# A change to a kernel

A Trainium2 kernel in Tile for eight cores. Each change is traced through the code before it is run; then its result is given, and at the end why.

## The inputs

From the reference program:

~~~python
D_MODEL = 1024
BATCH = 1
SEQ = 512
DEPTH = 2
RW_HEADS = 8
RW_HEAD_DIM = 64
RW_WIDTH = RW_HEADS * RW_HEAD_DIM
RW_DECAY_RANK = 64
RW_ICLR_RANK = 64
RW_GATE_RANK = 160
RW_GN_EPS = 64e-5
RW_PROJ = 3 * RW_WIDTH + RW_DECAY_RANK + RW_ICLR_RANK + RW_GATE_RANK
SC_WIDTH = 512
SC_CONV = 3
SC_PROJ = 3 * SC_WIDTH
AB_PROJ = RW_PROJ + SC_PROJ
AB_OUT_IN = RW_WIDTH + SC_WIDTH
DIL_PATTERNS = ((128, 1), (512, 4), (2048, 16))
N_GROUPS = 3
DIL_HEADS = 8
DIL_HEAD_DIM = 64
DIL_WIDTH = DIL_HEADS * DIL_HEAD_DIM
DIL_PROJ = N_GROUPS * 3 * DIL_WIDTH
BLOCK = 128
N_BUCKETS = 32
MAX_DISTANCE = 2048
D_FF = 4 * D_MODEL
N_EVEN = (DEPTH + 1) // 2
N_ODD = DEPTH // 2
DEEPNORM_ALPHA = (2 * DEPTH) ** 0.25
DEEPNORM_BETA = (8 * DEPTH) ** -0.25
LN_EPS = 1e-5
kernel_name = 'hybrid_rwkv7_shortconv_dilated_attn_trunk'
_drawn_inputs = setup_float32
def setup_float32(seed: int = 0) -> dict:
    key = jax.random.key(0)
    ks = iter(jax.random.split(key, 32))
    D = D_MODEL
    def nrm(shape, s):
        return s * jax.random.normal(next(ks), shape, jnp.float32)
    return {
        'x': nrm((BATCH, SEQ, D), 1.0),
        'c': nrm((BATCH, D), 1.0),
        'ada_w': nrm((DEPTH, D, 6 * D), 0.1 * D ** -0.5),
        'ada_b': nrm((DEPTH, 6 * D), 0.01),
        'ln_g': 1.0 + nrm((DEPTH, 2, D), 0.02),
        'ln_b': nrm((DEPTH, 2, D), 0.02),
        'ab_w_in': nrm((N_EVEN, D, AB_PROJ), D ** -0.5),
        'rw_mu': jax.random.uniform(next(ks), (N_EVEN, RW_PROJ), jnp.float32),
        'rw_w0': -2.0 + nrm((N_EVEN, RW_WIDTH), 1.0),
        'rw_w_up': nrm((N_EVEN, RW_DECAY_RANK, RW_WIDTH), RW_DECAY_RANK ** -0.5),
        'rw_a0': nrm((N_EVEN, RW_WIDTH), 0.5),
        'rw_a_up': nrm((N_EVEN, RW_ICLR_RANK, RW_WIDTH), RW_ICLR_RANK ** -0.5),
        'rw_g_up': nrm((N_EVEN, RW_GATE_RANK, RW_WIDTH), RW_GATE_RANK ** -0.5),
        'rw_k_k': 0.85 + nrm((N_EVEN, RW_WIDTH), 0.05),
        'rw_k_a': 1.0 + nrm((N_EVEN, RW_WIDTH), 0.05),
        'rw_r_k': nrm((N_EVEN, RW_HEADS, RW_HEAD_DIM), 0.1),
        'rw_lnx_g': 1.0 + nrm((N_EVEN, RW_WIDTH), 0.02),
        'rw_lnx_b': nrm((N_EVEN, RW_WIDTH), 0.02),
        'sc_conv_w': nrm((N_EVEN, SC_CONV, SC_WIDTH), SC_CONV ** -0.5),
        'ab_w_out': nrm((N_EVEN, AB_OUT_IN, D), DEEPNORM_BETA * AB_OUT_IN ** -0.5),
        'dil_w_qkv': nrm((N_ODD, D, DIL_PROJ), D ** -0.5),
        'dil_w_out': nrm((N_ODD, DIL_WIDTH, D), DEEPNORM_BETA * DIL_WIDTH ** -0.5),
        'rel_bias': nrm((N_BUCKETS, N_GROUPS * DIL_HEADS), 0.5),
        'mlp_w1': nrm((DEPTH, D, D_FF), D ** -0.5),
        'mlp_w2': nrm((DEPTH, D_FF, D), DEEPNORM_BETA * D_FF ** -0.5),
    }
def setup_float32(seed=0):
    import zlib
    import numpy as np
    out = dict(_drawn_inputs(seed))
    spreads = {}
    factors = {'ada_b': 4.023,
     'rw_w_up': 4.352,
     'rw_k_k': 123.112,
     'rw_k_a': 6.986,
     'rw_lnx_g': 77.726,
     'rw_lnx_b': 79.554}
    for name, (base, spread) in spreads.items():
        noise = np.random.default_rng([zlib.crc32(name.encode()), seed]).standard_normal(out[name].shape)
        drawn = base * np.exp(spread * noise) if base else spread * noise
        out[name] = jnp.asarray(drawn.astype(out[name].dtype))
    for name, factor in factors.items():
        out[name] = (out[name] * factor).astype(out[name].dtype)
    return out
def setup_inputs():
    return {k: jnp.asarray(v).astype(jnp.bfloat16) for k, v in setup_float32(0).items()}
~~~

## The kernel

This version passes the check below. Parts that the changes do not touch are left out, as marked.

~~~python
import math
from contextlib import ExitStack
import numpy as np
import ml_dtypes
import concourse.bass as bass
from concourse import mybir
from concourse.kernels.custom_comms.mesh import tile_mesh_allgather_device, tile_mesh_alltoall_device
F32 = mybir.dt.float32
BF = mybir.dt.bfloat16
U16 = mybir.dt.uint16
ALU = mybir.AluOpType
ACT = mybir.ActivationFunctionType
AX = mybir.AxisListType
GROUPS = [list(range(8))]
W8 = ("core_a", "core_b", "hbm")
ALPHA = 4.0 ** 0.25
LN_EPS = 1e-5
GN_EPS = 64e-5
NEG = -1.0e30
CDEC = math.exp(-0.5) / 2.0
SPANS = ((128, 1), (128, 4), (128, 16))
def input_shard_spec():
# ... lines 23 to 39 left out
def _bucket(dist):
    exact = 16
    d = np.maximum(dist, 1).astype(np.float32)
    logd = np.log(d / np.float32(exact)) / np.float32(math.log(2048 / exact))
    large = np.minimum(exact + (logd * np.float32(exact)).astype(np.int32), 31)
    return np.where(dist < exact, dist, large)
# ... lines 46 to 65 left out
def kernel(tc, ins, outs):
    nc = tc.nc
    PE, V, S, G, SY = nc.tensor, nc.vector, nc.scalar, nc.gpsimd, nc.sync
# ... lines 69 to 82 left out
    hv = nc.dram_tensor("hvec", [3, 512], BF, kind="Internal")
    with ExitStack() as stack:
        sb = stack.enter_context(tc.sbuf_pool(name="sb", bufs=1))
        psp = stack.enter_context(tc.psum_pool(name="psp", bufs=8))
        phase = ExitStack()
        pool = [phase.enter_context(tc.sbuf_pool(name="rw", bufs=1))]
        def T(shape, dt, name, tag=None, bufs=None):
            return pool[0].tile(shape, dt, name=name, tag=tag or name, bufs=bufs)
        def P(shape, dt, name):
            return sb.tile(shape, dt, name=name)
        def PS(name, dt=F32):
            return psp.tile([128, 512 if dt == F32 else 1024], dt, name=name, tag="ps")
        def mm(out, lhsT, rhs, start=True, stop=True):
            return PE.matmul(out, lhsT, rhs, start=start, stop=stop, skip_group_check=True)
        flip = [0]
        def ev(out, in_):
            flip[0] ^= 1
            if flip[0]:
                S.copy(out, in_)
            else:
                V.tensor_copy(out, in_)
        ENG = mybir.EngineType
        sched = tc.manual_schedule(engines={ENG.PE, ENG.Activation, ENG.DVE, ENG.SP})
        sched.__enter__()
        win = ins["ab_w_in"][0].rearrange("(k p) n -> p k n", p=128)
        rmu = ins["rw_mu"]
        ccol = T([128, 1], BF, "ccol")
        SY.dma_start(out=ccol[:], in_=ins["c"][0].rearrange("(p a) -> p a", a=1))
        cb = P([128, 448], BF, "cb")
        S.dma_start(out=cb[:, 0:128], in_=c_bf[:, 0:128])
        ident, anti = cb[:, 0:128], cb[:, 128:256]
        bdones, bdC = cb[:, 256:384], cb[:, 384:448]
        ada1 = T([128, 2048], BF, "ada1")
        SY.dma_start(out=ada1[:], in_=ins["ada_w"][0, :, 0:2048])
        adab_r = T([96, 128], BF, "adab_r")
        SY.dma_start(out=adab_r[:], in_=ins["ada_b"][:, :].flatten().rearrange("(a p) -> a p", p=128))
        xn = T([128, 4, 1024], BF, "xn")
        for a in range(4):
            SY.dma_start(out=xn[:, a, :], in_=ins["x"][0, a * 128:(a + 1) * 128, :])
        S.preload_act_table_set("exp_and_others")
        vrow = T([16, 128], BF, "vrow")
        G.memset(vrow[:], 0.0)
        def dup(row, src):
            return (
                row.rearrange("a (b p) -> a b p", b=2),
                src.unsqueeze(1).to_broadcast([1, 2, 64]),
            )
        G.dma_start(out=vrow[3:5, :], in_=rmu[0, 1536:1792].rearrange("(a p) -> a p", p=128))
# ... lines 131 to 155 left out
        csg = T([128, 1], F32, "csg")
        V.tensor_scalar(csg[:], cth[:], 0.5, 0.5, ALU.mult, ALU.add)
        cT = P([128, 1], BF, "cT")
        V.tensor_mul(cT[:], csg[:], ccol[:])
        def gemv(w, n, p, o_):
            for m in range(n):
                mm(p[:, o_ + m:o_ + m + 1], w[:, m * 128:(m + 1) * 128], cT[:])
# ... lines 163 to 168 left out
        def behind(dma, inst):
            tc.add_manual_dep(
                dma.ins, inst.ins.name,
                mybir.DependencyInfo(mybir.DependencyClass.Sync, mybir.DependencyReason.DATA),
                reason="bulk loads follow the exchange",
            )
# ... lines 175 to 224 left out
        for a in range(4):
            if a == 1:
                PE.transpose(p[:, 0:96], adab_r[:], ident[0:96, 0:96])
            for k in range(8):
                PE.transpose(
                    pxt[k // 2][:, k % 2 * 512 + a * 128:k % 2 * 512 + (a + 1) * 128],
                    xn[:, a, k * 128:(k + 1) * 128],
                    ident,
                )
        pvr = PS("p_vr", BF)
        PE.transpose(pvr[:, 0:16], vrow[:], ident[0:16, 0:16])
        adab = P([128, 96], F32, "adab")
        V.tensor_copy(adab[:], p[:, 0:96])
# ... lines 238 to 242 left out
        KS = (0, 5, 1, 6, 2, 3, 7, 4)
        uT = T([128, 8, 512], BF, "uT")
        for k in KS:
# ... lines 246 to 248 left out
            else:
                V.tensor_scalar(uT[:, k, :], px, mod0[:, 8 + k:9 + k], mod0[:, k:k + 1], ALU.mult, ALU.add)
        vec = T([128, 24], F32, "vec")
        V.tensor_copy(vec[:, 0:16], pvr[:, 0:16])
        omu = T([128, 6], F32, "omu")
        V.tensor_scalar(omu[:], vec[:, 0:6], -1.0, 1.0, ALU.mult, ALU.add)
        hvc = T([128, 5], F32, "hvc")
        V.tensor_scalar_mul(hvc[:, 0:2], vec[:, 6:8], 0.5)
        V.tensor_scalar_mul(hvc[:, 2:3], vec[:, 9:10], 0.5)
        V.tensor_scalar(hvc[:, 3:4], vec[:, 9:10], -0.5, 1.0, ALU.mult, ALU.add)
        V.tensor_scalar_mul(hvc[:, 4:5], vec[:, 8:9], -1.0)
        def pmm(lhs, n, name):
            p = PS("p_" + name)
            for k in KS:
                mm(p[0:n, :], lhs(k), uT[:, k, :], k == 0, k == 4)
            return p
        def mixa(p, n, idx, name):
            o = T([128, 512], BF, "mix_" + name)
            S.activation(o[0:n, :], p[0:n, :], ACT.Identity, scale=omu[0:n, idx:idx + 1])
            return o
        def mixb(o, p, n, idx):
            V.scalar_tensor_tensor(
                o[0:n, 1:512], p[0:n, 0:511], vec[0:n, idx:idx + 1], o[0:n, 1:512], ALU.mult, ALU.add
            )
        def mixs(o, p, idx, name):
            s_ = T([128, 256], BF, "spl_" + name)
            V.tensor_copy(s_[0:64, 0:1], o[0:64, 0:1])
            V.scalar_tensor_tensor(
                s_[0:64, 1:256], p[0:64, 0:255], vec[0:64, idx:idx + 1], o[0:64, 1:256], ALU.mult, ALU.add
            )
            V.scalar_tensor_tensor(
                s_[64:128, :], p[0:64, 255:511], vec[0:64, idx:idx + 1], o[0:64, 256:512], ALU.mult, ALU.add
            )
            return s_
        HV = ((0, 64), (64, 128))
        def split_mm(p, lhsT, rhs):
            for h, (lo, hi) in enumerate(HV):
                mm(p[lo:hi, 0:256], lhsT, rhs[:, h * 256:(h + 1) * 256])
        def c2(ap):
            return ap.rearrange("p (c t) -> p c t", c=2)
        fillers = []
        def fill(n=None):
            for _ in range(len(fillers) if n is None else min(n, len(fillers))):
                fillers.pop(0)()
# ... lines 293 to 302 left out
        thz = T([128, 256], F32, "thz")
        mkb = mixa(p_kb, 128, 1, "kb")
        S.activation(thz[:], pz[:, 0:256], ACT.Tanh, bias=hvc[:, 0:1], scale=0.5)
        tha = T([128, 256], BF, "tha")
        S.activation(tha[:], pa_[:, 0:256], ACT.Tanh, bias=hvc[:, 1:2], scale=0.5)
        S.preload_act_table_set("natural_log_exp_and_others")
        p_rh = pmm(lambda k: wA[:, k, 0, :], 128, "rh")
        kS = mixs(mkb, p_kb, 1, "k")
        kkr = T([128, 256], BF, "kkr")
        V.tensor_scalar_mul(kkr[:], kS[:], hvc[:, 4:5])
        ksq = T([128, 256], BF, "ksq")
        V.tensor_mul(ksq[:], kkr[:], kkr[:])
        V.tensor_tensor_scan(Lx[:, 1:257], thz[:], onesf[:], 0.0, ALU.add, ALU.add)
        pss = PS("p_ss")
        mm(pss[:, 0:256], bdones, ksq[:])
        p_vc = pmm(lambda k: wA[:, k, 2, :], 128, "vc")
        pv2 = PS("p_v2", BF)
        PE.transpose(pv2[:, 0:8], vrow2[:], ident[0:8, 0:8])
        Lc = T([128, 2, 129], F32, "Lc")
        l0 = Lx[:, :]
# ... lines 323 to 325 left out
        lss = T([128, 256], F32, "lss")
        S.activation(lss[:], pss[:, 0:256], ACT.Ln, bias=epsc[:, 3:4])
        rn = T([128, 256], F32, "rn")
        S.activation(rn[:], lss[:], ACT.Exp, scale=-0.5)
        E = T([128, 2, 129], BF, "E")
        S.activation(E[:], Lc[:], ACT.Exp, scale=-CDEC)
        Ei = T([128, 2, 128], BF, "Ei")
        S.activation(Ei[:], Lc[:, :, 1:129], ACT.Exp, scale=CDEC)
        nic = T([128, 256], BF, "nic")
        V.tensor_scalar(nic[:], tha[:], -0.5, -0.5, ALU.mult, ALU.add)
        nkk = T([128, 256], BF, "nkk")
        V.scalar_tensor_tensor(nkk[:], rn[:], 1e12, kkr[:], ALU.min, ALU.mult)
        AR = T([128, 2, 2, 128], BF, "AR")
        bb = T([128, 256], BF, "bb")
        V.tensor_mul(bb[:], nic[:], nkk[:])
        V.tensor_mul(AR[:, :, 0, :], c2(nkk[:]), E[:, :, 0:128])
        Bt = T([128, 256], BF, "Bt")
        V.tensor_mul(c2(Bt[:]), c2(bb[:]), Ei[:])
        mrh = mixa(p_rh, 128, 0, "rh")
        mvc = mixa(p_vc, 128, 2, "vc")
        rvc = T([64, 520], BF, "raw_vc")
        G.memset(rvc[:, 0:1], 0.0)
        S.copy(rvc[:, 1:513], p_vc[0:64, :])
        kmod = T([128, 256], BF, "kmod")
        G.tensor_scalar(kmod[:], tha[:], hvc[:, 2:3], hvc[:, 3:4], ALU.mult, ALU.add)
        kh = T([128, 256], BF, "kh")
        G.tensor_mul(kh[:], kmod[:], kS[:])
        Kt = T([128, 256], BF, "Kt")
        G.tensor_mul(c2(Kt[:]), c2(kh[:]), Ei[:])
        bdCm = T([64, 64], BF, "bdCm")
        G.tensor_scalar_mul(bdCm[:], bdC[0:64, :], vec[0:64, 2:3])
        p_gx = PS("p_gx")
        def gx(k, q):
            o_, n_ = (1, 128) if q == 0 else (0, 129)
            t0_ = q * 128 + o_ - 1
            mm(
                p_gx[q * 32:(q + 1) * 32, o_:129], w_lr[:, k, 256:288], uT[:, k, t0_:t0_ + n_],
                k == 0, k == 4,
            )
        def Z(name, w=256):
            t = T([128, w], BF, name)
            G.memset(t[:], 0.0)
            return t[:].rearrange("p (c t) -> p c t", c=2)
        Nd = [Z(f"Nd{h}") for h in range(2)]
        NdT = [Z(f"NdT{h}") for h in range(2)]
        No, AakT = [None, None], [None, None]
        def below(h, src, name, pat, base, mult):
            raw = T([128, 2, 128], BF, f"{name}_raw{h}")
            S.copy(raw[:], src)
            o = T([128, 2, 128], BF, f"{name}{h}")
            sh = [128, 2] + [n for _, n in pat[1:]]
            v = lambda t: t[:].rearrange("p c (a b) -> p c a b", b=16) if len(pat) == 3 else t[:]
            G.affine_select(v(o), v(raw), pat, ALU.is_ge, 0.0, base=base, channel_multiplier=mult)
            return o
        def causal(h, src):
            raw = T([128, 4, 128], BF, f"Ar_raw{h}")
            S.copy(raw[:], src)
            o = T([128, 2, 2, 128], BF, f"ArT{h}")
            G.affine_select(o[:].rearrange("p c a t -> p (c a) t"), raw[:], [[0, 4], [1, 128]], ALU.is_ge, 0.0, base=0, channel_multiplier=-1)
            return o[:, :, 0, :], o[:, :, 1, :]
        def mb(j):
            return mk[:, j, :].unsqueeze(1).to_broadcast([128, 2, 128])
        def hp(t, h):
            return t[HV[h][0]:HV[h][1]]
        def sigm(o, ge, m_, n):
            return [
                lambda: S.activation(ge, m_, ACT.Exp, scale=-1.0),
                lambda: S.activation(ge, ge, ACT.Ln, bias=epsc[0:n, 2:3]),
                lambda: S.activation(o, ge, ACT.Exp, scale=-1.0),
            ]
        def prod(name, h, lhs, rhs, add=None, eng=None):
            p = PS("p_" + name)
            o = T([128, 2, 128], BF, f"{name}{h}")
            for c in range(2):
                d = p[:, c * 128:(c + 1) * 128]
                mm(d, lhs[:, c, :], rhs[:, c, :], True, add is None)
                if add is not None:
                    mm(d, ident, add[:, c, :], False, True)
            (V.tensor_copy if eng else S.copy)(o[:], p[:, 0:256].rearrange("p (c t) -> p c t", c=2))
            return o
        R2 = (0, 1)
        N2, N2T, N4, N4T, D2T, N8, D3T, DT = ([None, None] for _ in range(8))
        Q, QT, X0, Q2, Q2T, X1, Q4T, X2, X3 = ([None, None] for _ in range(9))
        gs0 = T([128, 512], BF, "gs0")
        gs1 = T([128, 128], BF, "gs1")
        ge0 = T([128, 512], F32, "ge0")
        ge1 = T([128, 128], F32, "ge1")
        pbs = [PS("p_gb") for _ in R2]
        pns = [PS("p_n") for _ in R2]
        for h in R2:
            A_, B_ = hp(AR, h), hp(Bt, h)
            for c in range(2):
                mm(pns[h][:, c * 128:(c + 1) * 128], A_[:, c, 0, :], B_[:, c * 128:(c + 1) * 128])
            for c in range(2):
                mm(pbs[h][:, c * 128:(c + 1) * 128], B_[:, c * 128:(c + 1) * 128], A_[:, c, 0, :])
        pbv = [p[:, 0:256].rearrange("p (c t) -> p c t", c=2) for p in pbs]
        pnv = [p[:, 0:256].rearrange("p (c t) -> p c t", c=2) for p in pns]
        V.tensor_copy(vec[:, 16:24], pv2[:, 0:8])
        for h in R2:
            V.copy_predicated(Nd[h], mb(0), pnv[h])
            V.copy_predicated(NdT[h], mb(2), pbv[h])
        tok = [T([128, 2, 3, 64], BF, f"tok{h}") for h in R2]
        RHS = [T([128, 2, 128], BF, f"RHS{h}") for h in R2]
        def tokens(h, eng):
            p = PS("p_tok", BF)
            for c in range(2):
                cs = slice(c * 128, (c + 1) * 128)
                for j, src in enumerate((hp(AR, h)[:, c, 0, :], hp(Bt, h)[:, cs], hp(Kt, h)[:, cs])):
                    PE.transpose(p[:, (c * 3 + j) * 64:(c * 3 + j + 1) * 64], src, ident[HV[h][0]:HV[h][1], HV[h][0]:HV[h][1]])
            v = p[:, 0:384].rearrange("p (c j d) -> p c j d", c=2, j=3)
            eng(tok[h][:, :, 1:3, :], v[:, :, 1:3, :])
            eng(RHS[h][:, :, 0:64], v[:, :, 0, :])
        pvt = PS("p_vt")
        def values(h):
            for c in range(2):
                t_ = h * 256 + c * 128
                d = pvt[:, (2 * h + c) * 64:(2 * h + c + 1) * 64]
                mm(d, mvc[0:64, t_:t_ + 128], bdC[0:64, :], True, False)
                mm(d, rvc[0:64, t_:t_ + 128], bdCm[:], False, True)
        def gram_k(h):
            p = PS("p_gk")
            A_, K_ = hp(AR, h), hp(Kt, h)
            for c in range(2):
                mm(p[:, c * 128:(c + 1) * 128], K_[:, c * 128:(c + 1) * 128], A_[:, c, 0, :])
            return p[:, 0:256].rearrange("p (c t) -> p c t", c=2)
        def off_block(h):
            No[h] = below(h, pnv[h], "No", [[0, 2], [-16, 8], [0, 16]], -16, 1)
        def d2t(h):
            p = PS("p_D2T")
            for c in range(2):
                d = p[:, c * 128:(c + 1) * 128]
                mm(d, N2[h][:, c, :], NdT[h][:, c, :], True, False)
                mm(d, N2[h][:, c, :], ident, False, False)
                mm(d, ident, NdT[h][:, c, :], False, False)
                mm(d, ident, ident, False, True)
            D2T[h] = T([128, 2, 128], BF, f"D2T{h}")
            S.copy(D2T[h][:], p[:, 0:256].rearrange("p (c t) -> p c t", c=2))
        mm(p_gx[0:32, 0:1], zrow[:, 0:32], zrow[:, 0:1], True, True)
        p_g0 = PS("p_g0")
        p_m2 = PS("p_m2")
        def cond(w_, n, o_):
            for m in range(n):
                fillers.append(lambda m=m: mm(p_m2[:, o_ + m:o_ + m + 1], w_[:, m * 128:(m + 1) * 128], cT[:]))
        for k in KS:
            fillers.append(lambda k=k: mm(p_g0[:], w_lr[:, k, 128:256], uT[:, k, :], k == 0, k == 4))
        cond(ada2, 32, 0)
        for k in KS:
            for q in range(4):
                fillers.append(lambda k=k, q=q: gx(k, q))
        cond(ada3, 48, 32)
        fill(3)
        N2[0] = prod("N2", 0, NdT[0], Nd[0])
        N2T[0] = prod("N2T", 0, Nd[0], NdT[0], eng=1)
        off_block(0)
        N2[1] = prod("N2", 1, NdT[1], Nd[1])
        N2T[1] = prod("N2T", 1, Nd[1], NdT[1], eng=1)
        values(0)
        values(1)
        for h in R2:
            N4[h] = prod("N4", h, N2T[h], N2[h])
            N4T[h] = prod("N4T", h, N2[h], N2T[h], eng=1)
        off_block(1)
        tokens(0, V.tensor_copy)
        fill(1)
        d2t(0)
        N8[0] = prod("N8", 0, N4T[0], N4[0], eng=1)
        d2t(1)
        N8[1] = prod("N8", 1, N4T[1], N4[1], eng=1)
        pkv = [gram_k(0), gram_k(1)]
        for h in R2:
            AakT[h] = below(h, pkv[h], "AakT", [[0, 2], [1, 128]], -1, -1)
        for h in R2:
            V.tensor_copy(tok[h][:, :, 0, :], pvt[:, h * 128:(h + 1) * 128].rearrange("p (c d) -> p c d", c=2))
        for h in R2:
            D3T[h] = prod("D3T", h, N4[h], D2T[h], D2T[h])
        tokens(1, V.tensor_copy)
        fill(1)
        for h in R2:
            DT[h] = prod("DT", h, N8[h], D3T[h], D3T[h], eng=h)
        pav = PS("p_av")
        for h in R2:
            for c in range(2):
                mm(pav[:, (2 * h + c) * 64:(2 * h + c + 1) * 64], AakT[h][:, c, :], tok[h][:, c, 0, :])
        for h in R2:
            V.tensor_copy(RHS[h][:, :, 64:128], pav[:, h * 128:(h + 1) * 128].rearrange("p (c v) -> p c v", c=2))
        fill(3)
        for h in R2:
            QT[h] = prod("QT", h, No[h], DT[h], eng=1)
            Q[h] = prod("Q", h, DT[h], No[h])
        for h in R2:
            X0[h] = prod("X0", h, DT[h], RHS[h], eng=h)
        rS = mixs(mrh, p_rh, 0, "r")
        V.tensor_mul(AR[:, :, 1, :], c2(rS[:]), E[:, :, 1:129])
        fill(10)
        for h in R2:
            Q2T[h] = prod("Q2T", h, Q[h], QT[h], eng=1)
            Q2[h] = prod("Q2", h, QT[h], Q[h])
        for h in R2:
            X1[h] = prod("X1", h, QT[h], X0[h], X0[h], eng=h)
        pq2 = [PS("p_gq") for _ in R2]
        for h in R2:
            A_, B_, K_ = hp(AR, h), hp(Bt, h), hp(Kt, h)
            for c in range(2):
                for a, t in enumerate((B_, K_)):
                    mm(pq2[h][:, (2 * c + a) * 128:(2 * c + a + 1) * 128], t[:, c * 128:(c + 1) * 128], A_[:, c, 1, :])
        ArT = [causal(h, pq2[h][:].rearrange("p (a t) -> p a t", a=4)) for h in R2]
        ArbT, ArkT = [a for a, _ in ArT], [a for _, a in ArT]
        hh_, b_, c_ = mrh[64:128, :], mkb[64:128, :], mvc[64:128, :]
        cvf = T([128, 4, 512], F32, "cvf")
        zc, t0, t1 = cvf[64:128, 0, :], cvf[64:128, 1, :], cvf[64:128, 2, :]
        ycat = T([128, 8, 64], BF, "ycat")
        G.tensor_mul(zc, c_, hh_)
        G.tensor_scalar_mul(t0, zc, vec[64:128, 21:22])
        G.tensor_scalar_mul(t1[:, 1:512], zc[:, 0:511], vec[64:128, 20:21])
        G.tensor_add(t0[:, 1:512], t0[:, 1:512], t1[:, 1:512])
        G.tensor_scalar_mul(t1[:, 2:512], zc[:, 0:510], vec[64:128, 19:20])
        G.tensor_add(t0[:, 2:512], t0[:, 2:512], t1[:, 2:512])
        G.tensor_mul(ycat[64:128].rearrange("p s t -> p (s t)"), t0, b_)
        fill(10)
        mg0 = mixa(p_g0, 128, 4, "g0")
        lsh = T([64, 2], F32, "lsh")
        gd = T([64, 3], F32, "gdelta")
        gc = T([64, 3], F32, "gc")
        V.tensor_copy(lsh[:, 0:1], Lx[64:128, 64:65])
        V.tensor_copy(lsh[:, 1:2], Lx[64:128, 192:193])
        V.tensor_sub(gd[:, 0:1], Lx[0:64, 192:193], Lx[0:64, 64:65])
        V.scalar_tensor_tensor(gd[:, 1:2], Lx[0:64, 256:257], Lx[0:64, 192:193], lsh[:, 0:1], ALU.subtract, ALU.add)
        V.tensor_sub(gd[:, 2:3], lsh[:, 1:2], lsh[:, 0:1])
        S.activation(gc[:], gd[:], ACT.Exp, scale=-CDEC)
        p_ln = PS("p_ln", BF)
        PE.transpose(p_ln[:, 0:64], lnr[:], ident[0:64, 0:64])
        lnc = P([128, 64], F32, "lnc")
        V.tensor_copy(lnc[:], p_ln[:, 0:64])
        for a_ in (16, 32, 40, 56, 64, 80, 88):
            G.tensor_scalar_add(adab[:, a_:a_ + 8], adab[:, a_:a_ + 8], 1.0)
        aff = []
        for n_ in range(4):
            t = P([128, 4, 8], F32, f"aff_{n_}")
            g_, b_ = lnc[:, n_ * 8:n_ * 8 + 8], lnc[:, 32 + n_ * 8:40 + n_ * 8]
            G.tensor_scalar_mul(t[:, 2, :], g_, ALPHA)
            G.tensor_scalar_mul(t[:, 3, :], b_, ALPHA)
            if n_ == 3:
                G.tensor_copy(t[:, 0, :], g_)
                G.tensor_copy(t[:, 1, :], b_)
            aff.append(t)
        for h in R2:
            Q4T[h] = prod("Q4T", h, Q2[h], Q2T[h], eng=1)
        for h in R2:
            X2[h] = prod("X2", h, Q2T[h], X1[h], X1[h], eng=h)
        mixb(mg0, p_g0, 128, 4)
        pm = PS("p_m")
        ph = PS("p_h")
        py = PS("p_y")
        mm(ph[0:64, 0:256], zrow[:, 0:64], zrow[:, 0:256], True, False)
        for c in range(4):
            h, cc = divmod(c, 2)
            mm(ph[0:64, c * 64:(c + 1) * 64], tok[h][:, cc, 2, :], tok[h][:, cc, 0, :], False, False)
        fill(12)
        sg0 = sigm(gs0[:], ge0[:], mg0[:], 128)
        for h in R2:
            X3[h] = prod("X3", h, Q4T[h], X2[h], X2[h], eng=h)
        sg0[0]()
        fill(len(fillers) - 48)
        ms2 = P([128, 80], F32, "ms2")
        gate2 = V.tensor_copy(ms2[:, 0:32], p_m2[:, 0:32])
        mg2 = P([128, 8, 32], F32, "mg2")
        tile_mesh_allgather_device(tc, mg2[:], ms2[:, 0:32], "R p f -> S p R f", replica_groups=GROUPS)
        rk = T([128, 256], BF, "rk")
        V.scalar_tensor_tensor(rk[:], rS[:], vec[:, 16:17], kh[:], ALU.mult, ALU.mult)
        mgx = T([128, 128], BF, "mix_gx")
        S.activation(mgx[:], p_gx[:, 1:129], ACT.Identity, scale=omu[:, 5:6])
        V.scalar_tensor_tensor(mgx[:], p_gx[:, 0:128], vec[:, 5:6], mgx[:], ALU.mult, ALU.add)
        vS = T([128, 256], BF, "spl_v")
        sg1 = sigm(gs1[:], ge1[:], mgx[:], 128)
# ... lines 600 to 607 left out
        def load_mlp(l, alloc, g_):
            w1[l] = alloc([128, 8, 512], BF, f"w1_{l}")
            d = SY.dma_start(out=w1[l][:], in_=ins["mlp_w1"][l].rearrange("(k p) n -> p k n", p=128))
            behind(d, g_)
            w2[l] = alloc([128, 4, 1024], BF, f"w2_{l}")
            d = SY.dma_start(out=w2[l][:], in_=ins["mlp_w2"][l].rearrange("(k p) n -> p k n", p=128))
            behind(d, g_)
        load_mlp(0, P, gate2)
        Zs = T([64, 4, 64], BF, "Zs")
        MT = T([64, 4, 64], BF, "MT")
        QyT = T([64, 2, 256], BF, "QyT")
        pq = [PS("p_q") for _ in R2]
        def xw(c):
            return X3[c // 2][:, c % 2, 0:64]
        def xu(c):
            return X3[c // 2][:, c % 2, 64:128]
        def state(c):
            mm(ph[0:64, c * 64:(c + 1) * 64], tok[c // 2][:, c % 2, 1, :], xu(c), False, c == 0)
        def trans(c):
            m_ = pm[0:64, c * 64:(c + 1) * 64]
            mm(m_, xw(c), tok[c // 2][:, c % 2, 1, :], True, False)
            mm(m_, ident[0:64, 0:64], ident[0:64, 0:64], False, True)
        def query(c):
            h, cc = divmod(c, 2)
            q_ = pq[h][0:64, cc * 128:(cc + 1) * 128]
            mm(q_, xw(c), ArbT[h][:, cc, :], True, False)
            mm(q_, ident[HV[h][0]:HV[h][1], HV[h][0]:HV[h][1]], hp(AR, h)[:, cc, 1, :], False, True)
        def yout(c, lhs, rhs, stop):
            h, cc = divmod(c, 2)
            mm(py[HV[h][0]:HV[h][1], cc * 128:(cc + 1) * 128], lhs, rhs, False, stop)
        def carry(c):
            mm(ph[0:64, c * 64:(c + 1) * 64], MT[:, c, :], Zs[:, c, :], False, True)
            V.tensor_scalar_mul(Zs[:, c + 1, :], ph[0:64, c * 64:(c + 1) * 64], gc[:, c:c + 1])
        def gmm(h):
            lo, hi = HV[h]
            hs = slice(h * 256, (h + 1) * 256)
            mm(pg[lo:hi, 256:512], gup[:, 0, :], gs0[:, hs], True, False)
            for q in range(2):
                mm(pg[lo:hi, 256 + q * 128:384 + q * 128], gup[:, 1 + 2 * h + q, :], gs1[:], False, True)
        def mod_in(mod_, mg, n_, a_):
            V.reduce_sum(mod_, mg[:].rearrange("p r f -> p f r"), AX.X)
            V.tensor_add(mod_, mod_, adab[:, a_:a_ + n_])
        abk = [P([128, 8, 2], BF, f"abk{n_}") for n_ in range(3)]
        def affine(n_, mod_, sc, sh):
            t = aff[n_]
            g_, b_ = lnc[:, n_ * 8:n_ * 8 + 8], lnc[:, 32 + n_ * 8:40 + n_ * 8]
            V.tensor_mul(t[:, 0, :], g_, mod_[:, sc * 8:sc * 8 + 8])
            V.tensor_mul(t[:, 1, :], b_, mod_[:, sc * 8:sc * 8 + 8])
            V.tensor_add(t[:, 1, :], t[:, 1, :], mod_[:, sh * 8:sh * 8 + 8])
            V.tensor_scalar_mul(abk[n_][:, :, 0], t[:, 0, :], -1.0)
            V.tensor_copy(abk[n_][:, :, 1], t[:, 1, :])
# ... lines 659 to 685 left out
        for h in range(2):
            V.scalar_tensor_tensor(
                vS[HV[h][0]:HV[h][1], :], rvc[:, h * 256:(h + 1) * 256], vec[0:64, 2:3], mvc[0:64, h * 256:(h + 1) * 256], ALU.mult, ALU.add
            )
        V.tensor_mul(bon[:], pbo[:, 0:256], vS[:])
# ... lines 691 to 701 left out
        def shift_rows(n_, wide, blk_w, out_by=S.copy, mid=None):
# ... lines 703 to 716 left out
            for m in range(nb):
                n = 64 if m == 4 else 128
                PE.transpose(p[:, m * 128:m * 128 + n], cc[0:n, m, :], ident[0:n, 0:n])
            if out_by is None:
                return out_, p[:, 0:out_.shape[-1]]
            out_by(out_[:], p[:, 0:out_.shape[-1]])
            return out_
        fill()
        p = PS("p_xo", BF)
        for k in range(8):
            PE.transpose(p[:, k * 64:(k + 1) * 64], xo[:, k * 128:(k + 1) * 128], ident[0:64, 0:64])
        xa = P([128, 8, 64], BF, "xa0")
        p_xo = p
# ... lines 730 to 735 left out
        gy = T([128, 256], F32, "gy")
        V.scalar_tensor_tensor(gy[:], py[:, 0:256], vec[:, 17:18], gate[:], ALU.mult, ALU.mult)
        gbon = T([128, 256], F32, "gbon")
        V.scalar_tensor_tensor(gbon[:], bon[:], vec[:, 18:19], gate[:], ALU.add, ALU.mult)
        V.tensor_mul(gy[:], gy[:], gvr[:])
        for h, (lo, hi) in enumerate(HV):
            V.tensor_add(
                ycat[0:64, 4 * h:4 * h + 4, :].rearrange("p s t -> p (s t)"), gy[lo:hi, :], gbon[lo:hi, :]
            )
        V.tensor_copy(ms2[:, 32:80], p_m2[:, 32:80])
# ... lines 746 to 748 left out
        H = P([128, 4, 128], BF, "Hank")
# ... lines 750 to 757 left out
        for j, (g, o_) in enumerate(((0, 0), (0, 128), (1, 0), (2, 0))):
            SY.dma_start(out=H[:, j, :], in_=bass.AP(hva.tensor, hva.offset + g * 512 + o_, [(1, 128), (1, 128)]))
        sched.__exit__(None, None, None)
        yR = P([128, 8, 64], BF, "yR")
        tile_mesh_alltoall_device(tc, yR[:], ycat[:], replica_groups=GROUPS)
        mg3 = P([128, 8, 48], F32, "mg3")
        tile_mesh_allgather_device(tc, mg3[:], ms2[:, 32:80], "R p f -> S p R f", replica_groups=GROUPS)
# ... lines 765 to 768 left out
        dwo = T([64, 8, 1024], BF, "dwo")
        sched = tc.manual_schedule(engines={ENG.PE, ENG.Activation, ENG.DVE})
        sched.__enter__()
        def warm(n):
            p = PS("p_warm")
            for _ in range(n):
                mm(p[:], onesD[:], zmov[:])
        def stat(st, rsq, k):
            mm(st[:, 0:128], onesD[:], rsq[:, k].rearrange("p a t -> p (a t)"), k == 0, k == 7)
        def own_norm(rsq, ms, rs, idx):
            d = T([128, 8, 64], BF, f"ln_d{idx}", "ln_d")
            V.tensor_sub(d[:], rsq[:, :, 0, :], ms[:].unsqueeze(1).to_broadcast([128, 8, 64]))
            z = T([128, 8, 64], BF, f"ln_z{idx}", "ln_z")
            return d, z
        def affine_to(o, z, af, j, ks):
            for k in ks:
                if k % 2:
                    S.activation(o[:, k, :], z[:, k, :], ACT.Identity, bias=af[:, j + 1, k:k + 1], scale=af[:, j, k:k + 1])
                else:
                    V.tensor_scalar(o[:, k, :], z[:, k, :], af[:, j, k:k + 1], af[:, j + 1, k:k + 1], ALU.mult, ALU.add)
        def moments(st, epsv, idx):
            msq = T([128, 64], F32, f"ln_q{idx}", "ln_q")
# ... lines 791 to 793 left out
            if epsv is None:
                V.tensor_scalar(vr[:], vr[:], 0.0, LN_EPS, ALU.max, ALU.add)
            else:
                V.scalar_tensor_tensor(vr[:], vr[:], 0.0, epsv[:], ALU.max, ALU.add)
            lv = T([128, 64], F32, f"ln_l{idx}", "ln_l")
            S.activation(lv[:], vr[:], ACT.Ln)
# ... lines 800 to 802 left out
        def exchange(n, shared):
            cm = tc.collective(replica_groups=GROUPS, shared_outs=shared, sems=n)
            cc = cm.__enter__()
            incs = {}
            def send(q, o_, i_, kind, pat):
                incs[q] = cc.remote_dma_broadcast_einops(o_, i_, remote_sem=cc.sems[q], **{kind: pat})
            def wait(q):
                cc.wait_inc(cc.sems[q], incs[q], acquire=[shared[q]])
            return send, wait, lambda: cm.__exit__(None, None, None)
        class Next:
            def __init__(self, idx, base, scaled):
                self.idx, self.base, self.scaled = idx, base, scaled
                self.gs = [T([128, 8, 2, 64], BF, f"ug{idx}_{q}", f"ug{q}", 2) for q in range(4)]
                self.svg = T([128, 8, 64], BF, f"svg{idx}", "svg", 2)
                self.shared = [g_[:] for g_ in self.gs] + [self.svg[:]]
                if scaled:
                    self.fg = T([128, 8, 64], BF, f"fgt{idx}", "fgt")
                    self.shared.append(self.fg[:])
                self.ra = T([128, 8, 64], BF, f"ra{idx}", "ra", 2)
                self.sv = T([128, 64], BF, f"sv{idx}", "sv", 2)
            def link(self, send, wait, done):
                self.send, self.wait, self.done, self.seen = send, wait, done, set()
            def piece(self, q, src):
                a_ = aff[self.idx][:, 0, 2 * q:2 * q + 2].unsqueeze(2).to_broadcast([128, 2, 64])
                V.tensor_mul(self.ra[:, 2 * q:2 * q + 2], src, a_)
                self.send(self.base + q, self.gs[q][:], self.ra[:, 2 * q:2 * q + 2], "repeat", "R p f t -> S p R f t")
            def ug(self, k):
                if k // 2 not in self.seen:
                    self.seen.add(k // 2)
                    self.wait(self.base + k // 2)
                return self.gs[k // 2][:, :, k % 2, :]
            def close(self, st, rsq, epsv, mid=None):
                idx, b_ = self.idx, self.base
                ms, vr, lv = moments(st, epsv, idx)
                V.tensor_copy(self.sv[0:64, :], ms[0:64, :])
                S.activation(self.sv[64:128, :], lv[64:128, :], ACT.Exp, scale=0.5)
                self.send(b_ + 4, self.svg[:], self.sv[:], "repeat", "R p f -> S p R f")
                rs = T([128, 64], BF, f"ln_r{idx}", "ln_r", 2)
                S.activation(rs[:], lv[:], ACT.Exp, scale=-0.5)
                if self.scaled:
                    self.send(b_ + 5, self.fg[:], rs[:], "repeat", "R p f -> S p R f")
                    self.wait(b_ + 5)
                self.wait(b_ + 4)
                if mid:
                    mid()
# ... lines 848 to 881 left out
            def tail():
                stat(st, rsq, 6)
                stat(st, rsq, 7)
                return nx.close(st, rsq, None)
# ... lines 886 to 890 left out
        def mlp(nx, tail, l, mod, idx, corr, beside=None, after=None):
            ug = nx.ug
            hps = [PS("p_h1") for _ in range(4)]
            def fc1(m, k):
                return mm(hps[m][:].rearrange("p (r t) -> p r t", r=8), w1[l][:, k, m * 128:(m + 1) * 128], ug(k), k == 0, False)
            hT = T([128, 4, 512], BF, f"hT{idx}", "hT")
            hr = T([128, 4, 512], BF, f"hr{idx}", "hr")
            def piece(q, ms_):
                for m in ms_:
                    for k in (2 * q, 2 * q + 1):
                        g_ = fc1(m, k)
                return g_
# ... lines 903 to 920 left out
            PIECES = ((0, 1), (2, 3), (4, 5), (6,), (7,))
# ... lines 922 to 932 left out
            def fc2(n, ks):
                if n not in pys:
                    pys[n] = PS("p_y2")
                for k in ks:
                    mm(pys[n][:], w2[l][:, k, n * 128:(n + 1) * 128], hT[:, k, :], k == 0, k == 3)
            def evac(n):
                q, j = (n // 2, n % 2) if n < 6 else (n - 3, 0)
                o, i_ = yss[q][:, :, j, :], pys[n][:].rearrange("p (s t) -> p s t", s=8)
                sc = mod[:, 40 + n:41 + n]
                if n % 2:
                    S.activation(o, i_, ACT.Copy, scale=sc)
                else:
                    V.tensor_scalar_mul(o, i_, sc)
                if n == PIECES[q][-1]:
                    send(q, yrs[q][:], yss[q][:], "rearrange", "R p S f t -> S p R f t")
# ... lines 948 to 969 left out
            def stat2(q):
                if after:
                    for k in (2 * q, 2 * q + 1):
                        stat(st, rsq, k)
                    return
                for k in (2 * q, 2 * q + 1):
                    for a in range(2):
                        mm(stc[0:64, a:a + 1], rsq[:, k, a, :], onesD[:, 0:1], False, k == 7)
# ... lines 978 to 1028 left out
        def load_mod():
            mod_in(mod1[:], mg3, 48, 48)
            affine(1, mod1, 1, 0)
            affine(2, mod1, 4, 3)
        def load_qkv(g_):
            for j in range(9):
                behind(SY.dma_start(out=wq[:, :, j, :], in_=wqv[:, :, bass.ds(pid * 64 + j * 512, 64)]), g_)
            behind(SY.dma_start(out=dwo[:], in_=ins["dil_w_out"][0].rearrange("(r p) n -> p r n", p=64)), g_)
        SL = {"q0": (0, 0), "q1": (0, 1), "k0": (1, 0), "k1": (1, 1), "q2": (2, 0), "v0": (2, 1), "k2": (3, 0), "v1": (3, 1), "v2": (4, 0)}
# ... lines 1038 to 1043 left out
        def proj(nn, j, q):
            if j not in pts:
                pts[j] = PS("p_qkv")
            for k in (2 * q, 2 * q + 1):
                for hf, n in enumerate(names[j]):
                    w_ = wq[:, k, int(n[1]) * 3 + col[n[0]], :]
                    l_ = mm(pts[j][hf * 64:hf * 64 + 64, :].rearrange("p (r t) -> p r t", r=8), w_, nn.ug(k), k == 0, False)
            return l_
        def shift(nn, j):
            for hf, n in enumerate(names[j]):
                i_ = int(n[1]) * 3 + col[n[0]]
                l_ = mm(pts[j][hf * 64:hf * 64 + 64, :], corq[0][:, i_ * 64:(i_ + 1) * 64], nn.svg[:].rearrange("p r t -> p (r t)"), False, True)
            return l_
        def after(step, nn):
            if step == 0:
                proj(nn, 0, 0)
                proj(nn, 1, 0)
            elif step == 1:
                corq[0] = shift_rows(1, 1, lambda k, m: wq[:, k, :, :].rearrange("p a d -> p (a d)")[:, m * 128:min(m * 128 + 128, 576)], out_by=None, mid=lambda: nn.stat())
            else:
                S.copy(corq[0][0][:], corq[0][1])
                corq[0] = corq[0][0]
                for q in (1, 2, 3):
                    for j in (0, 1):
                        proj(nn, j, q)
        nx, xa = mlp(nx, tail, 0, mod0, 1, corr0, (load_mod, load_qkv), after)
        fg = nx.fg[:].rearrange("p r t -> p (r t)")
        def perm(ap, g):
            if g == 0:
                return ap.rearrange("p (b t) -> p b t", b=4)
            if g == 1:
                return ap.rearrange("p (l r) -> p r l", r=4)
            return ap.rearrange("p (l m r) -> p m l r", m=4, r=4)
        def slot(ap, g):
            return ap.rearrange("p (m l r) -> p m l r", m=4, r=4) if g == 2 else ap.rearrange("p (b t) -> p b t", b=4)
        def views(n):
            j, hf = SL[n]
            g = int(n[1])
            ps_ = slice(hf * 64, hf * 64 + 64)
            return slot(qk[n], g), perm(pts[j][ps_, :], g), perm(fg[ps_, :], g)
        def take(n):
            dv, src, f_ = views(n)
            if n == "q2":
                S.mul(dv, src, 0.125)
                V.tensor_mul(dv, dv, f_)
            elif n[0] == "q":
                V.scalar_tensor_tensor(dv, src, 0.125, f_, ALU.mult, ALU.mult)
            else:
                V.tensor_mul(dv, src, f_)
        def blk_(n, b):
            return qk[n][:, b * 128:(b + 1) * 128]
        SETS = (
# ... lines 1096 to 1107 left out
        def score(si):
            g, hk, prs = SETS[si]
            n = len(prs)
            p = PS("p_s")
            mm(p[:, 0:n * 128].rearrange("p (b t) -> p b t", b=n), H[:, hk, :], anti.unsqueeze(1).to_broadcast([128, n, 128]), True, False)
            for j, (qb, kb) in enumerate(prs):
                mm(p[:, j * 128:(j + 1) * 128], blk_(f"q{g}", qb), blk_(f"k{g}", kb), False, j == n - 1)
            V.reduce_max(mx[:, si, 4 - n:4], p[:, 0:n * 128].rearrange("p (b t) -> p b t", b=n), AX.X)
        def row(g):
            si = (0, 2, 3)[g]
            prow[g] = PS("p_row")
            dv = perm(prow[g][0:1, :], g)
            for b in range(4):
                rhs = ident.rearrange("p (l r) -> p l r", r=4) if g == 2 else ident
                mm(dv[:, b], mxb[:, si, b:b + 1], rhs)
        ptt = {}
        def score_t(si):
            g, hk, prs = SETS[si]
            n = len(prs)
            p = PS("p_t")
            ptt[si] = p
            mm(p[:, 0:n * 128].rearrange("p (b t) -> p b t", b=n), anti, H[:, hk, :].unsqueeze(1).to_broadcast([128, n, 128]), True, False)
            for j, (qb, kb) in enumerate(prs):
                mm(p[:, j * 128:(j + 1) * 128], blk_(f"k{g}", kb), blk_(f"q{g}", qb), False, False)
        pt = {}
        def expo(si):
            g, hk, prs = SETS[si]
            n = len(prs)
            p = ptt[si]
            mv = perm(nM[:], g)
            if g == 2:
                mm(p[:, 0:512].rearrange("p (m l r) -> p m l r", m=4, r=4), ones[0:1, :], mv, False, True)
            else:
                mm(p[:, 0:n * 128].rearrange("p (b t) -> p b t", b=n), ones[0:1, :], mv[:, 4 - n:4], False, True)
            pt[si] = T([128, 512], BF, f"pt{si}")
            S.activation(pt[si][:, 0:n * 128], p[:, 0:n * 128], ACT.Exp)
        def tokmaj(gs_):
            p = PS("p_vt", BF)
            for i_, g in enumerate(gs_):
                hf = SL[f"v{g}"][1]
                for b in range(4):
                    PE.transpose(p[:, (i_ * 4 + b) * 64:(i_ * 4 + b + 1) * 64], blk_(f"v{g}", b), ident[hf * 64:hf * 64 + 64, hf * 64:hf * 64 + 64])
            n = 4 * len(gs_)
            o_, i_ = vtk[:, gs_[0] * 4:gs_[0] * 4 + n, 0:64], p[:, 0:n * 64].rearrange("p (a d) -> p a d", d=64)
            V.tensor_mul(o_, i_, ftk[:, gs_[0] * 4:gs_[0] * 4 + n].unsqueeze(2).to_broadcast([128, n, 64]))
        def weigh(si):
            g, hk, prs = SETS[si]
            ov = perm(po[:, :], g)
            for j, (qb, kb) in enumerate(prs):
                pb_ = pt[si][:, j * 128:(j + 1) * 128]
                if g == 2:
                    pb_ = pb_.rearrange("p (l r) -> p l r", r=4)
                mm(ov[:, qb], vtk[:, g * 4 + kb, :], pb_, False, si == 3)
# ... lines 1161 to 1268 left out
~~~

## The check

Each version is built for the chip and then run in the instruction-level simulator with its race detector on. The run must end, and the outputs must be finite and agree with the reference within bounds. A version can fail by a data race, a semaphore race, a deadlock, NaN or inf, wrong values, a read of memory that it has not written, or a refusal by the build. The simulator fills memory that was never written with NaN and refuses most reads of bytes that still belong to an earlier tile. Tile gives a tile its slot at its first write; tiles of one tag take their slots in the order in which the code first writes them, while other ready work may be reordered; a deadlock over slots is found when the kernel is built.

## Change 1, to the kernel above

~~~diff
--- before.py
+++ after.py
@@ -102,7 +102,7 @@
             else:
                 V.tensor_copy(out, in_)
         ENG = mybir.EngineType
-        sched = tc.manual_schedule(engines={ENG.PE, ENG.Activation, ENG.DVE, ENG.SP})
+        sched = tc.manual_schedule(engines={ENG.PE, ENG.Activation, ENG.DVE, ENG.SP, ENG.Pool})
         sched.__enter__()
         win = ins["ab_w_in"][0].rearrange("(k p) n -> p k n", p=128)
         rmu = ins["rw_mu"]
@@ -346,6 +346,12 @@
         rvc = T([64, 520], BF, "raw_vc")
         G.memset(rvc[:, 0:1], 0.0)
         S.copy(rvc[:, 1:513], p_vc[0:64, :])
+        def Z(name, w=256):
+            t = T([128, w], BF, name)
+            G.memset(t[:], 0.0)
+            return t[:].rearrange("p (c t) -> p c t", c=2)
+        Nd = [Z(f"Nd{h}") for h in range(2)]
+        NdT = [Z(f"NdT{h}") for h in range(2)]
         kmod = T([128, 256], BF, "kmod")
         G.tensor_scalar(kmod[:], tha[:], hvc[:, 2:3], hvc[:, 3:4], ALU.mult, ALU.add)
         kh = T([128, 256], BF, "kh")
@@ -354,6 +360,13 @@
         G.tensor_mul(c2(Kt[:]), c2(kh[:]), Ei[:])
         bdCm = T([64, 64], BF, "bdCm")
         G.tensor_scalar_mul(bdCm[:], bdC[0:64, :], vec[0:64, 2:3])
+        hh_, b_, c_ = mrh[64:128, :], mkb[64:128, :], mvc[64:128, :]
+        cvf = T([128, 4, 512], F32, "cvf")
+        zc, t0, t1 = cvf[64:128, 0, :], cvf[64:128, 1, :], cvf[64:128, 2, :]
+        ycat = T([128, 8, 64], BF, "ycat")
+        G.tensor_mul(zc, c_, hh_)
+        G.tensor_scalar_mul(t0, zc, vec[64:128, 21:22])
+        G.tensor_scalar_mul(t1[:, 1:512], zc[:, 0:511], vec[64:128, 20:21])
         p_gx = PS("p_gx")
         def gx(k, q):
             o_, n_ = (1, 128) if q == 0 else (0, 129)
@@ -362,12 +375,6 @@
                 p_gx[q * 32:(q + 1) * 32, o_:129], w_lr[:, k, 256:288], uT[:, k, t0_:t0_ + n_],
                 k == 0, k == 4,
             )
-        def Z(name, w=256):
-            t = T([128, w], BF, name)
-            G.memset(t[:], 0.0)
-            return t[:].rearrange("p (c t) -> p c t", c=2)
-        Nd = [Z(f"Nd{h}") for h in range(2)]
-        NdT = [Z(f"NdT{h}") for h in range(2)]
         No, AakT = [None, None], [None, None]
         def below(h, src, name, pat, base, mult):
             raw = T([128, 2, 128], BF, f"{name}_raw{h}")
@@ -479,27 +486,32 @@
         off_block(0)
         N2[1] = prod("N2", 1, NdT[1], Nd[1])
         N2T[1] = prod("N2T", 1, Nd[1], NdT[1], eng=1)
-        values(0)
-        values(1)
         for h in R2:
             N4[h] = prod("N4", h, N2T[h], N2[h])
             N4T[h] = prod("N4T", h, N2[h], N2T[h], eng=1)
+            values(h)
         off_block(1)
-        tokens(0, V.tensor_copy)
-        fill(1)
+        pkv = [gram_k(0), gram_k(1)]
+        rS = T([128, 256], BF, "spl_r")
+        V.tensor_copy(rS[0:64, 0:1], mrh[0:64, 0:1])
+        V.scalar_tensor_tensor(rS[0:64, 1:256], p_rh[0:64, 0:255], vec[0:64, 0:1], mrh[0:64, 1:256], ALU.mult, ALU.add)
+        def keys(h):
+            AakT[h] = below(h, pkv[h], "AakT", [[0, 2], [1, 128]], -1, -1)
+        keys(0)
         d2t(0)
         N8[0] = prod("N8", 0, N4T[0], N4[0], eng=1)
+        keys(1)
         d2t(1)
         N8[1] = prod("N8", 1, N4T[1], N4[1], eng=1)
-        pkv = [gram_k(0), gram_k(1)]
-        for h in R2:
-            AakT[h] = below(h, pkv[h], "AakT", [[0, 2], [1, 128]], -1, -1)
+        tokens(0, V.tensor_copy)
+        G.tensor_add(t0[:, 1:512], t0[:, 1:512], t1[:, 1:512])
+        G.tensor_scalar_mul(t1[:, 2:512], zc[:, 0:510], vec[64:128, 19:20])
+        V.scalar_tensor_tensor(rS[64:128, :], p_rh[0:64, 255:511], vec[0:64, 0:1], mrh[0:64, 256:512], ALU.mult, ALU.add)
+        for h in R2:
+            D3T[h] = prod("D3T", h, N4[h], D2T[h], D2T[h])
         for h in R2:
             V.tensor_copy(tok[h][:, :, 0, :], pvt[:, h * 128:(h + 1) * 128].rearrange("p (c d) -> p c d", c=2))
-        for h in R2:
-            D3T[h] = prod("D3T", h, N4[h], D2T[h], D2T[h])
         tokens(1, V.tensor_copy)
-        fill(1)
         for h in R2:
             DT[h] = prod("DT", h, N8[h], D3T[h], D3T[h], eng=h)
         pav = PS("p_av")
@@ -508,15 +520,14 @@
                 mm(pav[:, (2 * h + c) * 64:(2 * h + c + 1) * 64], AakT[h][:, c, :], tok[h][:, c, 0, :])
         for h in R2:
             V.tensor_copy(RHS[h][:, :, 64:128], pav[:, h * 128:(h + 1) * 128].rearrange("p (c v) -> p c v", c=2))
-        fill(3)
+        fill(2)
         for h in R2:
             QT[h] = prod("QT", h, No[h], DT[h], eng=1)
             Q[h] = prod("Q", h, DT[h], No[h])
         for h in R2:
             X0[h] = prod("X0", h, DT[h], RHS[h], eng=h)
-        rS = mixs(mrh, p_rh, 0, "r")
         V.tensor_mul(AR[:, :, 1, :], c2(rS[:]), E[:, :, 1:129])
-        fill(10)
+        fill(2)
         for h in R2:
             Q2T[h] = prod("Q2T", h, Q[h], QT[h], eng=1)
             Q2[h] = prod("Q2", h, QT[h], Q[h])
@@ -530,18 +541,9 @@
                     mm(pq2[h][:, (2 * c + a) * 128:(2 * c + a + 1) * 128], t[:, c * 128:(c + 1) * 128], A_[:, c, 1, :])
         ArT = [causal(h, pq2[h][:].rearrange("p (a t) -> p a t", a=4)) for h in R2]
         ArbT, ArkT = [a for a, _ in ArT], [a for _, a in ArT]
-        hh_, b_, c_ = mrh[64:128, :], mkb[64:128, :], mvc[64:128, :]
-        cvf = T([128, 4, 512], F32, "cvf")
-        zc, t0, t1 = cvf[64:128, 0, :], cvf[64:128, 1, :], cvf[64:128, 2, :]
-        ycat = T([128, 8, 64], BF, "ycat")
-        G.tensor_mul(zc, c_, hh_)
-        G.tensor_scalar_mul(t0, zc, vec[64:128, 21:22])
-        G.tensor_scalar_mul(t1[:, 1:512], zc[:, 0:511], vec[64:128, 20:21])
-        G.tensor_add(t0[:, 1:512], t0[:, 1:512], t1[:, 1:512])
-        G.tensor_scalar_mul(t1[:, 2:512], zc[:, 0:510], vec[64:128, 19:20])
         G.tensor_add(t0[:, 2:512], t0[:, 2:512], t1[:, 2:512])
         G.tensor_mul(ycat[64:128].rearrange("p s t -> p (s t)"), t0, b_)
-        fill(10)
+        fill(11)
         mg0 = mixa(p_g0, 128, 4, "g0")
         lsh = T([64, 2], F32, "lsh")
         gd = T([64, 3], F32, "gdelta")
~~~

### Trace

1. The diff, in its order.
   - `manual_schedule(engines=...)` gains `ENG.Pool`.
   - `Z`, `Nd`, `NdT` (four bf16 [128,256] tiles zeroed by `G.memset`) move up to just after the `rvc` copy.
   - `hh_, b_, c_`, `cvf`, `ycat`, and three Pool ops (`zc`; `t0` from `vec[64:128, 21:22]`; `t1` from `vec[64:128, 20:21]`) move up, to before `p_gx = PS("p_gx")`.
   - `values(h)` enters the N4 loop; `pkv` moves ahead of `d2t`; `mixs` for `rS` is unrolled into three DVE ops; `keys(h)` wraps the AakT `below`.
   - `tokens(0, ...)` moves after N8; two conv ops on `t0`/`t1` move there; the D3T loop goes ahead of the `tok` copies from `pvt`.
   - Filler counts change: two `fill(1)` removed, 3 to 2, 10 to 2, 10 to 11.
   - The last two conv ops stay near `causal`.

2. Pool in the manual schedule. Can Pool, now held to code order, wait for something behind it? The printed run is `G.memset(rvc)`, four memsets, `kmod`, `kh`, `Kt`, `bdCm`, then conv ops, then `affine_select`s. `kmod` needs `tha` and `hvc`; `kh` needs `kS`; `Kt` needs `Ei`; all are written earlier in the code by ACT or DVE. `below` writes `raw` with `S.copy` before the select reads it. Each printed producer sits ahead of its consumer, so there is no cycle among them. Pool's share of `tile_mesh_allgather_device` is not printed.

3. `Nd`/`NdT`. Each is memset whole by `G.memset(t[:], 0.0)`, then written by `V.copy_predicated(Nd[h], mb(0), pnv[h])`, and only afterwards read by `prod("N2", ...)`. The memset still precedes the predicated write. `Z` is defined before use and nothing between needed its old place. Sound.

4. The three early conv ops: operands.
   - `G.tensor_mul(zc, c_, hh_)` reads `mvc[64:128]` and `mrh[64:128]`. Both come from `mixa(..., 128, ...)`, an ACT activation over `o[0:n, :]` with n = 128, printed above the new place. All 512 columns are written. `mkb` is older still. Closed.
   - All operands are in SBUF, on partitions 64 to 127, so Pool touches no PSUM.
   - `zc`, `t0` and `t1` are separate planes of `cvf`, so the first two writes cover planes 0 and 1 in full. The third writes columns 1 to 511 of plane 2.

5. The scalars of those ops. Who writes `vec[64:128, 21:22]` and `vec[64:128, 20:21]` before this place? `vec = T([128, 24], F32, "vec")` has 24 columns. The first writer is `V.tensor_copy(vec[:, 0:16], pvr[:, 0:16])`, which covers columns 0 to 15 only. Columns 16 to 23 get their values from `V.tensor_copy(vec[:, 16:24], pv2[:, 0:8])`. That line stands after `pnv = ...` and before the `copy_predicated` loop. The diff does not move it.
   - Before the change, the conv block stood after `causal`, far below that copy, so reads of columns 19 to 21 followed the write.
   - After the change the order is: `zc`, `t0` (column 21), `t1` (column 20), then `p_gx`, helper definitions, `pbs`/`pns` matmuls, and only then the copy into columns 16 to 23.
   - `pv2` itself is filled earlier by `PE.transpose(pv2[:, 0:8], vrow2[:], ...)`, but that is PSUM; the reads go to `vec` in SBUF.

6. Could Tile make the Pool op wait for the later copy? Dependencies are tracked from access history in the order the code is traced. At the trace of `G.tensor_scalar_mul(t0, zc, vec[64:128, 21:22])` no printed write of column 21 exists, so there is no read-after-write edge to it. The later DVE copy instead gets a write-after-read edge on this Pool op. The copy therefore waits until the wrong read has finished. Extra time cannot help: the order is fixed on every schedule. The left-out lines between the two printed copies could in principle touch these columns, but the unchanged copy after `pnv` is the printed line that gives them the conv weights.

7. What is read. The tile `vec` owns a slot since its first write to columns 0 to 15; columns 20 and 21 of partitions 64 to 127 have no printed writer yet. The simulator fills such bytes with NaN. All of `t0` takes column 21 as its multiplier, and `t1[:, 1:512]` takes column 20. The sum passes on through `t0` into `ycat[64:128]` and the all-to-all. Column 19, read by the moved `G.tensor_scalar_mul(t1[:, 2:512], zc[:, 0:510], vec[64:128, 19:20])`, is safe: that line follows `tokens(0, ...)`, after the copy.

8. PSUM slots, eight for tag "ps". After `off_block(1)` the long-lived tiles are `p_rh`, `p_gx`, `p_g0`, `pvt`, plus `pkv` 0 and 1: six, leaving two for `prod` and `d2t`. `keys(0)` and `keys(1)` free the two `pkv` tiles through `S.copy`, which comes ahead of later first writes. `p_rh` is held until the second `scalar_tensor_tensor` after `tokens(0)`. Earlier, during the N4 loop, `pns[1]`, `p_rh`, `p_gx`, `p_g0`, `pvt` make five. No count passes eight.

9. `pvt` accumulation. Each 64-column region runs `True, False` then `False, True` before the next region starts. The Trainium skill's PSUM page says a first_mm matmul clears the bits of its bank and quadrants, not the data; finished regions therefore survive the next start, with N4 matmuls going to other banks.

10. `rS`. The unrolled form writes rows 0 to 63 column 0, then 1 to 255, and rows 64 to 127 whole, with index 0 as `mixs(mrh, p_rh, 0, "r")` did. All three precede `V.tensor_mul(AR[:, :, 1, :], ...)`. Closed.

11. Filler counts. The total is 8 + 32 + 32 + 48 = 120. Before `mixa(p_g0, ...)` the new text pops 3 + 2 + 2 + 11 = 18, at least the 8 that finish `p_g0`. With `fill(12)`, 30 are popped; `fill(len(fillers) - 48)` pops 42, leaving `cond(ada3)`'s 48. All of `ada2` and `gx` are done before `gate2` and `mgx`. Closed.

12. Order of `tokens` and the `tok` copies. `tokens(h)` writes planes 1 and 2 of `tok[h]` and columns 0 to 63 of `RHS[h]`; the copy from `pvt` writes plane 0 before `pav` reads it. Closed.

13. Weighing. One fault stands, and it holds on every schedule: Pool multiplies by `vec` columns 21 and 20 before `V.tensor_copy(vec[:, 16:24], pv2[:, 0:8])` gives them any value. No printed line closes it. NaN in the result would be its consequence; the first event is the read of unwritten bytes. The forecast is a failure by that read.

Verdict before the run: it reads memory that it has not written, or goes out of bounds (chance of passing: 4 in 100).

### Result

The version read memory that it had not written, or went out of bounds.

~~~text
concourse.bass_interp.WorkerFailure: Worker process crashed during simulation: 1 (exit code 1), 2 (exit code 1), 3 (exit code 1), 4 (exit code 1), 5 (exit code 1), 6 (exit code 1), 7 (exit code 1), 8 (exit code 1)
Worker 1 raised RuntimeError: Attempt to read data for sbuf tensor vec_284 (id: 40) accessed memory that's uninitialized
(The other workers' errors are in this exception's `raised`, and on stderr.)
~~~

## Trying a fix

Steps 5 to 7 found this fault. The message's `vec_284` is the tile `vec`; the message gives no column, and the first such read is column 21 by `G.tensor_scalar_mul(t0, ...)`. The copy into columns 16 to 23 has to be traced ahead of the moved Pool block.

~~~diff
--- before.py
+++ after.py
@@ -361,4 +361,5 @@
         bdCm = T([64, 64], BF, "bdCm")
         G.tensor_scalar_mul(bdCm[:], bdC[0:64, :], vec[0:64, 2:3])
+        V.tensor_copy(vec[:, 16:24], pv2[:, 0:8])
         hh_, b_, c_ = mrh[64:128, :], mkb[64:128, :], mvc[64:128, :]
         cvf = T([128, 4, 512], F32, "cvf")
@@ -428,5 +429,4 @@
         pbv = [p[:, 0:256].rearrange("p (c t) -> p c t", c=2) for p in pbs]
         pnv = [p[:, 0:256].rearrange("p (c t) -> p c t", c=2) for p in pns]
-        V.tensor_copy(vec[:, 16:24], pv2[:, 0:8])
         for h in R2:
             V.copy_predicated(Nd[h], mb(0), pnv[h])
~~~

The copy now precedes the reads of columns 21, 20 and 19, so Tile gives Pool a true dependency on it. `pv2` is already transposed there, and its PSUM slot is released earlier, so no slot count rises. DVE keeps a valid order, since the copy waits only for an earlier PE transpose. The remaining risk is a fault the read hid, likely in Pool's new fixed order around the left-out collective code. A pass is expected. Chance of passing: 85 in 100.

The patched version passed the check.

The pass confirms that the early reads of `vec` were the fault, and that no second fault that the check can see lay behind them; the patched version was not run on a chip. The patch cures it: Pool now waits for values that it needs. The two hunks are one move. Of Pool's three early conv ops, the two that read columns 21 and 20 now wait for that DVE copy; `G.tensor_mul(zc, c_, hh_)` does not read `vec` and needs no wait for it. The rest of the change stays.

## Why change 1 failed

The deciding rule comes from the code and from Tile's access tracking: a read depends on the writes traced before it, so a read traced ahead of its producer has none, and the later write can only wait behind it.

In the kernel before the change the same Pool lines stood after `causal`, below the copy that fills those columns.

A chip would be harmed: the code makes Pool multiply by whatever bytes lie there, spoiling `t0` and then `ycat[64:128]`. On a chip this was not run.

The trace in hindsight. The forecast was right. Step 5 decided it, by setting columns 20 and 21 against the two copies into `vec` and their places; step 6 added that no edge could bring the later copy forward. Recounted: the two copies cover columns 0 to 15 and 16 to 23; the fillers are 8 + 32 + 32 + 48 = 120, and 3 + 2 + 2 + 11 = 18, then 12, then 42 leave 48; six long-lived PSUM tiles follow `off_block(1)`. Step 2 is wrong where it says that each printed producer sits ahead of its consumer, but the copy into `vec[:, 16:24]` stands behind two conv ops that read it, as step 5 itself shows; no cycle comes of this, since those reads get no edge to the copy. The result and the repair together settle the doubt in step 6 about left-out lines writing those columns: bytes of `vec` were unwritten, and moving that one copy removed the fault. Step 2 left the Pool part of the unprinted collective open; the patched version, which keeps Pool in the manual schedule, shows that it built and ran.

To carry over. When a block of operations is moved up, list each column of a shared vector tile that it reads and find the copy that fills those columns, since a tile filled by several partial copies may be only half written at the new place.
